# A change to a kernel

A Trainium2 kernel in Tile. Each change is traced through the code before it is run; then its result is given, and at the end why.

## The inputs

From the reference program:

~~~python
D_MODEL = 2048
BATCH = 1
SEQ = 128
DEPTH = 2
DEC_BATCH = 1
DEC_SEQ = 128
PAST_LEN = 128
GRID_W = 64
N_MIXERS = 2
N_HYENA = (DEPTH + 1) // 2
N_RET = DEPTH // 2
D_FF = 4 * D_MODEL
EPS = 1e-6
HYENA_ORDER = 2
FILTER_BANDS = 16
FILTER_EMB = 1 + 2 * FILTER_BANDS
FILTER_WIDTH = 64
DECAY_FAST_PCT = 0.3
DECAY_SLOW_PCT = 1.5
DECAY_TARGET = 1e-2
MIN_DECAY = math.log(DECAY_TARGET) / DECAY_SLOW_PCT
MAX_DECAY = math.log(DECAY_TARGET) / DECAY_FAST_PCT
RET_HEADS = 8
RET_DK = D_MODEL // RET_HEADS
RET_DV = 2 * D_MODEL // RET_HEADS
RET_CHUNK = 128
ROPE_BASE = 10000.0
kernel_name = "hyena_retnet_prefix_dit_step"
~~~

The reference program's inputs, by name, type and shape:

~~~text
x_prompt: float32 [1, 128, 2048]
x_sample: float32 [1, 128, 2048]
state_ret: float32 [1, 1, 2, 8, 256, 512]
c: float32 [1, 2048]
c_ctx: float32 [2048]
w_ada: float32 [2, 2048, 12288]
b_ada: float32 [2, 12288]
norm_g: float32 [2, 2, 2048]
final_g: float32 [2048]
hy_w_in: float32 [1, 2048, 6144]
hy_b_in: float32 [1, 6144]
hy_conv_w: float32 [1, 3, 6144]
hy_conv_b: float32 [1, 6144]
hy_f_w1: float32 [1, 33, 64]
hy_f_b1: float32 [1, 64]
hy_f_w2: float32 [1, 64, 64]
hy_f_b2: float32 [1, 64]
hy_f_w3: float32 [1, 64, 64]
hy_f_b3: float32 [1, 64]
hy_f_freq: float32 [1, 3, 64]
hy_f_wout: float32 [1, 64, 8192]
hy_f_skip: float32 [1, 2, 2048]
hy_w_out: float32 [1, 2048, 2048]
hy_b_out: float32 [1, 2048]
ret_w_qkvg: float32 [1, 2048, 12288]
ret_decay: float32 [1, 2, 8]
ret_gn_g: float32 [1, 4096]
ret_w_o: float32 [1, 4096, 2048]
mlp_w1: float32 [2, 2048, 8192]
mlp_w2: float32 [2, 8192, 2048]
~~~

## The kernel

This version passes the check below. Parts that the changes do not touch are left out, as marked.

~~~python
import math
from collections import deque
from contextlib import ExitStack
import numpy as np
import concourse.bass as bass
import concourse.tile as tile
from concourse import mybir
from concourse._compat import with_exitstack
F32 = mybir.dt.float32
F32R = mybir.dt.float32r
AF = mybir.ActivationFunctionType
ALU = mybir.AluOpType
PSUM = bass.MemoryType.PSUM
P = 128
D = 2048
KT = 16
EPS = 1e-6
LOOK = 3
NRAW = 5
LEAD = 3
FILL = 3
NORM_SEQ = ("a0 c a1 a2 s c a3 s c w a4 s c a5 s c".split(), "a6 s w w c a7 s c s c s w".split())
FIRST = 6
FIRST_AT = 21
LAST = 3
PI_SAFE = 3.1415925
_COLS = {}
_n = 0
for _name, _cnt in (("b_in", 48), ("taps", 144), ("conv_b", 48), ("b_out", 16), ("norm_g", 64),
                    ("final_g", 16), ("gn_g", 32), ("b_ada", 192), ("c", 32), ("decay", 16), ("t", 1)):
    _COLS[_name] = (_n, _cnt)
    _n += _cnt
NCOL = _n
_HC = {"ident": 0, "ones": 128, "C": 256, "nS": 384, "C1": 512, "S": 640, "Ci": 768, "nSi": 896}
NHC = 1024
_RC = {"cos": 0, "sin": 128, "q0": 256, "q1": 384, "kcol": 512, "dpos": 514, "dneg": 642, "mlow": 770, "mup": 898}
NRC = 1026
NRK = 514
class _Late:
    pool = None
    def tile(self, *a, **k):
        return self.pool.tile(*a, **k)
@with_exitstack
def hybrid_trunk_kernel(ctx: ExitStack, tc, a):
    nc = tc.nc
    V, S, T, G = nc.vector, nc.scalar, nc.tensor, nc.gpsimd
    ctx.enter_context(tc.manual_schedule())
    per = ctx.enter_context(tc.tile_pool(name="per", bufs=1))
    rawp = ctx.enter_context(tc.tile_pool(name="raw", bufs=NRAW))
    splp = ctx.enter_context(tc.tile_pool(name="spl", bufs=LOOK + 1))
    hp = ctx.enter_context(tc.tile_pool(name="hp", bufs=8))
    nrm = ctx.enter_context(tc.tile_pool(name="nrm", bufs=1))
    adap = ctx.enter_context(tc.tile_pool(name="adap", bufs=1))
    pacc = ctx.enter_context(tc.tile_pool(name="pacc", bufs=3, space=PSUM))
    pside = ctx.enter_context(tc.tile_pool(name="pside", bufs=5, space=PSUM))
    cols = per.tile([P, NCOL], F32, name="cols")
    nc.sync.dma_start(out=cols, in_=a["cols"])
    hc = [per.tile([P, 256], F32, name="hc"), None]
    xT = [per.tile([P, 2, 256], F32, name=f"xT{i}") for i in range(8)]
    def col(name, i, n=1):
        o = _COLS[name][0] + i
        return cols[:, o:o + n]
    def hcm(name):
        o = _HC[name]
        return hc[0][:, o:o + 128] if o < 256 else hc[1][:, o - 256:o - 128]
    def x_of(j):
        return xT[j // 2][:, j % 2, :]
    eps = per.tile([P, 1], F32, name="eps")
    V.memset(eps, EPS)
    kcol = per.tile([P, 2], F32, name="kcol")
    cact = per.tile([P, KT, 2], F32, name="cact")
    cpad = per.tile([P, KT, 32], F32, name="cpad")
    V.memset(cpad, 0.0)
    sel = per.tile([P, 2, 32], F32, name="sel")
# ... lines 75 to 77 left out
    modT = [per.tile([P, 6, KT, 2], F32, name=f"mod{l}") for l in range(2)]
    Amod = [per.tile([P, 2, KT, 2], F32, name=f"amod{l}") for l in range(2)]
    gbo = per.tile([P, KT, 2], F32, name="gbo")
    plan = []
    loads = []
    sums = deque()
# ... lines 84 to 89 left out
    def key(u):
        if u[0] != "w":
            return u[1:5]
        return (u[1], u[2]) if u[1] in halved else u[1]
    def close_plan():
        seen = set()
        for u in plan:
            if u is None:
                continue
            k = key(u)
            uses[k] = uses.get(k, 0) + 1
            if k not in seen:
                seen.add(k)
                if u[0] != "w":
                    src = a["w_ada"][k]
                else:
                    src = a[u[1][0]][u[1][1:]]
                    if u[1] in halved:
                        src = src[:, 1024 * u[2]:1024 * u[2] + 1024]
                loads.append((k, src))
    def dma_more():
        while stream["dma"] < len(loads) and stream["live"] < NRAW:
            k, src = loads[stream["dma"]]
            t = rawp.tile([P, 2048], F32, tag="raw", name="raw")
            nc.sync.dma_start(out=t[:, 0:src.shape[-1]], in_=src)
            raws[k] = t
            stream["dma"] += 1
            stream["live"] += 1
    def used(k):
        uses[k] -= 1
        if uses[k] == 0:
            del raws[k]
            stream["live"] -= 1
            dma_more()
    def ada_finish(l, v, half, ps):
        ks = slice(8 * half, 8 * half + 8)
        tr = nrm.tile([P, 8, 32], F32, tag="adatr", name="adatr")
        V.transpose(out=tr.rearrange("p k m -> p (k m)"), in_=ps)
# ... lines 128 to 142 left out
    def add_bias_out(j):
        x = x_of(j)
        for r in range(2):
            S.activation(out=x[:, r * 128:(r + 1) * 128], in_=x[:, r * 128:(r + 1) * 128], func=AF.Identity,
                         bias=gbo[:, j, r:r + 1], scale=1.0)
    def ada_state_of(u):
        k = u[1:4]
        if k not in ada_state:
            left = sum(1 for w in plan if w is not None and w[0] != "w" and w[1:4] == k)
            ada_state[k] = {"left": left, "started": False}
        st_ = ada_state[k]
        st_["left"] -= 1
        return st_
    def ada_mm(st_, lhsT, rhs, last):
        if "ps" not in st_:
            st_["ps"] = pside.tile([P, 256], F32, tag="s", name="ada_ps")
        for c in range(4):
            T.matmul(st_["ps"][32 * c:32 * c + 32, :], lhsT, rhs[:, 256 * c:256 * c + 256],
                     start=not st_["started"], stop=last, tile_position=(0, 32 * c))
        st_["started"] = True
# ... lines 163 to 168 left out
            def run():
                if red.pop("todo", None):
                    ada_reduce(u, st_)
# ... lines 172 to 175 left out
    def ada_reduce(u, st_):
        for r in range(2):
            ada_mm(st_, sel[:, r, :], st_["acc"][:, r], r == 1)
        ada_finish(*u[1:4], st_["ps"])
    def ada_pe(u):
        st_ = ada_state_of(u)
        w = raws[u[1:5]].rearrange("p (k c) -> p k c", k=2)
        for k in range(2):
            ada_mm(st_, cpad[:, 2 * u[4] + k, :], w[:, k], k == 1 and st_["left"] == 0 and "acc" not in st_)
        used(u[1:5])
        ada_done(u, st_)
    def ada_dve(u):
# ... lines 188 to 191 left out
        if "acc" not in st_:
            while sums:
                sums.popleft()()
            st_["acc"] = adap.tile([P, 2, 1024], F32, tag="adaacc", name="adaacc")
        acc = st_["acc"][:, r]
# ... lines 197 to 204 left out
    def consume():
# ... lines 206 to 221 left out
        wh = splp.tile([P, 8, 128], F32R, tag="wh", name="wh")
        wl = splp.tile([P, 8, 128], F32R, tag="wl", name="wl")
        whf = wh.rearrange("p k c -> p (k c)")
        S.copy(whf, src)
        V.tensor_tensor(out=wl.rearrange("p k c -> p (k c)"), in0=src, in1=whf.bitcast(F32), op=ALU.subtract)
# ... lines 227 to 232 left out
    clock = {"step": 0, "seq": 0}
    def flush(every=False):
        n = len(pending)
        while pending and (n or every):
            n -= 1
            more = pending.popleft()()
            if callable(more):
                pending.append(more)
    def at(delay, f):
        clock["seq"] += 1
        side.append((clock["step"] + delay, clock["seq"], f))
        side.sort(key=lambda e: e[:2])
    def run_one():
        side.pop(0)[2]()
    def tick():
        clock["step"] += 1
        while side and side[0][0] <= clock["step"]:
            run_one()
    def drain_side():
        while side:
            run_one()
    def order(n, n_half, lead=LEAD):
        lead = min(lead, n) if n_half > 1 else 0
        return ([(t, h) for h in range(n_half) for t in range(lead)]
                + [(t, h) for t in range(lead, n) for h in range(n_half)])
    def products(acc, w, x, first, last):
        wh, wl = w
        T.matmul(acc, wh, x[:, 0:256], start=first, stop=False)
        T.matmul(acc, wh, x[:, 256:512], start=False, stop=False)
        T.matmul(acc, wl, x[:, 0:256], start=False, stop=last)
    def next_w():
        while not ready:
            consume()
        return ready.popleft()[1:]
    def gemm(act, n_half, evacs, mid=None, first=None, clear=None):
        accs, opens = {}, {}
        todo = order(len(evacs), n_half, FIRST if first else LEAD)
        def open_acc(t):
            opens.setdefault(t, True)
            if first is None or t >= FIRST:
                accs[t] = pacc.tile([P, 256], F32, tag="acc", name="acc")
            elif t < FIRST // 2:
                bank = pacc.tile([P, 512], F32, tag="acc", name="acc2")
                clear(bank)
                accs[t], accs[t + FIRST // 2] = bank[:, 0:256], bank[:, 256:512]
                opens[t] = opens[t + FIRST // 2] = False
        def done(t):
            pending.append(lambda ev=evacs[t], acc=accs.pop(t): ev(acc))
        def step(t, hf):
            if hf == 0:
                open_acc(t)
            wh, wl = next_w()
            for k in range(8):
                products(accs[t], (wh[:, k, :], wl[:, k, :]), act(hf * 8 + k),
                         hf == 0 and k == 0 and opens[t], hf == n_half - 1 and k == 7)
            top_up()
            flush()
            if hf == n_half - 1:
                if t - FIRST // 2 in accs:
                    done(t - FIRST // 2)
                done(t)
            tick()
        def group(hf):
            ws_ = [(t, next_w()) for t in range(LEAD)]
            if hf == 0:
                for t, _ in ws_:
                    open_acc(t)
            for k in range(8):
                for t, (wh, wl) in ws_:
                    products(accs[t], (wh[:, k, :], wl[:, k, :]), act(hf * 8 + k), hf == 0 and k == 0,
                             hf == n_half - 1 and k == 7 and clear is None)
        if first is not None:
            for t, hf in todo[:FIRST]:
                first(t)
                step(t, hf)
            mid()
            group(1)
            top_up()
            todo = todo[FIRST + LEAD:]
        elif mid is not None:
            todo = todo[LEAD:]
            group(0)
            mid()
            group(1)
            for t in range(LEAD):
                done(t)
                flush()
                if len(ready) < LOOK:
                    consume()
                tick()
            todo = todo[LEAD:]
        for t, hf in todo:
            step(t, hf)
    def gemm_v(act, ev):
        accs = [pacc.tile([P, 512], F32, tag="acc", name="accv") for _ in range(2)]
        for i in range(8):
            while not ready:
                consume()
            _, wh, wl = ready.popleft()
            wh, wl = (w.rearrange("p (k c) n -> p k (c n)", k=2) for w in (wh, wl))
            for k in range(2):
                x = act(2 * i + k)
                first, last = i == 0 and k == 0, i == 7 and k == 1
                for r in range(2):
                    hi, lo = (x[:, o + r * 128:o + (r + 1) * 128] for o in (0, 256))
                    T.matmul(accs[r], hi, wh[:, k, :], start=first, stop=False)
                    T.matmul(accs[r], hi, wl[:, k, :], start=False, stop=False)
                    T.matmul(accs[r], lo, wh[:, k, :], start=False, stop=last)
            top_up()
            flush()
            if i == 7:
                pending.append(lambda: ev(accs))
            tick()
    def fill():
        if stream["unit"] < len(plan) and plan[stream["unit"]] is not None and plan[stream["unit"]][0] == "ap":
            consume()
    def top_up():
        while len(ready) < stream["look"] and consume():
            pass
    sq_acc = [None]
    def warm(func):
        t = nrm.tile([P, 1], F32, tag="warm", name="warm")
        S.activation(out=t, in_=eps, func=func)
    def residual(l, vec, j, acc, last):
        x = x_of(j)
        for r in range(2):
            V.scalar_tensor_tensor(out=x[:, r * 128:(r + 1) * 128], in0=acc[:, r * 128:(r + 1) * 128],
                                   scalar=modT[l][:, vec, j, r:r + 1], in1=x[:, r * 128:(r + 1) * 128],
                                   op0=ALU.mult, op1=ALU.add)
        if last:
            square(j)
    def square(j):
        if j == 0:
            sq_acc[0] = nrm.tile([P, 256], F32, tag="sqacc", name="sqacc")
            S.activation(out=sq_acc[0], in_=x_of(0), func=AF.Square)
            return
        sq = nrm.tile([P, 256], F32, tag="sq", name="sq")
        if j == 15:
            V.tensor_tensor(out=sq, in0=x_of(j), in1=x_of(j), op=ALU.mult)
        else:
            S.activation(out=sq, in_=x_of(j), func=AF.Square)
        if j < 15:
            V.tensor_tensor(out=sq_acc[0], in0=sq_acc[0], in1=sq, op=ALU.add)
        else:
            sq_acc.append(sq)
    def rstd_a():
        ps = pside.tile([P, 2], F32, tag="s", name="ms_ps")
        sqs = [sq_acc[0], sq_acc.pop()]
        for r in range(2):
            for i, sq in enumerate(sqs):
                T.matmul(ps[:, r:r + 1], sq[:, r * 128:(r + 1) * 128], hcm("ones")[:, 0:1],
                         start=(i == 0), stop=(i == 1))
        rt = nrm.tile([P, 2], F32, tag="rt", name="rt")
        S.activation(out=rt, in_=ps, func=AF.Sqrt, bias=eps)
        V.reciprocal(rt, rt)
        dg = nrm.tile([P, 2, 128], F32, tag="dg", name="dg")
# ... lines 389 to 392 left out
    def rstd_b(dg):
        rp = pside.tile([P, 256], F32, tag="s", name="rstd_ps")
        T.matmul(rp, hcm("ones"), dg.rearrange("p r t -> p (r t)"), start=True, stop=True)
        return rp
    def rstd_of():
        return rstd_b(rstd_a())
    def norm_mod(l, h, pool):
        fill()
        dg = rstd_a()
        fill()
        rstd = rstd_b(dg)
        for _ in range(FILL):
            fill()
        tiles = []
        norm_tiles(l, h, rstd, pool, NORM_SEQ[0], tiles)
        def mid():
            norm_tiles(l, h, rstd, pool, NORM_SEQ[1], tiles)
        return (lambda k: tiles[k // 2][:, k % 2, :]), mid
    def norm_tiles(l, h, rstd, nt, seq, tiles, small=False):
        def stage_a(i):
            t = h32 = nt.tile([P, 2, 256], F32, tag="nt", name="nt") if small else \
                nt.tile([P, 2, 512], F32, tag="u", name="nt")[:, :, 0:256]
            V.tensor_tensor(out=t, in0=xT[i], in1=rstd.unsqueeze(1).broadcast_to([P, 2, 256]), op=ALU.mult)
            for k in range(2):
                kt = 2 * i + k
                for r in range(2):
                    sc, sh = Amod[l][:, h, kt, r:r + 1], modT[l][:, 3 * h, kt, r:r + 1]
                    o, x = h32[:, k, r * 128:(r + 1) * 128], t[:, k, r * 128:(r + 1) * 128]
                    if (k, r) != (1, 1):
                        S.activation(out=o, in_=x, func=AF.Identity, scale=sc, bias=sh)
                    else:
                        V.tensor_scalar(out=o, in0=x, scalar1=sc, scalar2=sh, op0=ALU.mult, op1=ALU.add)
            return h32
        def stage_c(h32):
            ht = hp.tile([P, 2, 512], F32R, tag="h", name="ht")
            S.copy(ht[:, :, 0:256], h32)
            return h32, ht
        def stage_s(h32, ht):
            V.tensor_tensor(out=ht[:, :, 256:512], in0=h32, in1=ht[:, :, 0:256].bitcast(F32), op=ALU.subtract)
            tiles.append(ht)
# ... lines 433 to 441 left out
    def split_to(dst, src):
        S.copy(dst[:, 0:256], src)
        return lambda: V.tensor_tensor(out=dst[:, 256:512], in0=src, in1=dst[:, 0:256].bitcast(F32), op=ALU.subtract)
    hy_in = []
    for b in range(8):
        hy_in += [part * 16 + 2 * b + i for part in range(3) for i in range(2)]
    def ws(name, idx, n, n_half):
        return [("w",) + idx(t, h) for t, h in order(n, n_half)]
    def full(name, *lead):
        return lambda t, h: ((name,) + lead + (t,), h)
    def weave(main, extra, head=0, tail=0):
        span, m = main[head:len(main) - tail], len(extra)
        out, j = main[:head], 0
        n, i = sum(u[1][0] != "w_o" for u in span), 0
        for u in span:
            out.append(u)
            i += u[1][0] != "w_o"
            while j < m and (j + 1) * n <= (i + 1) * m:
                out.append(extra[j])
                j += 1
        return out + extra[j:] + main[len(main) - tail:]
    def ada(l, vs, n_pe, lead=0):
        out = []
        for half in range(2):
            for v in vs:
                for i in range(8):
                    if (i + 1) * n_pe // 8 > i * n_pe // 8 or (half == 0 and v == vs[0] and i < lead):
                        out.append(("ap", l, v, half, i))
                    else:
                        out += [("ad", l, v, half, i, k, r) for k in range(2) for r in range(2)]
                if n_pe < 8:
                    out += [None] * 4
        return out
    def mlp_plan(l):
        out = []
        for q in range(4):
            out += ws("w1", lambda t, h: (("w1", l, 16 * q + t), h), 16, 2)
            out += ws("w2", lambda t, h: (("w2", l, q, t), h), 16, 2)
        return out
    def wo_plan(g):
        return [("w", ("w_o", g, t // 2), t % 2) for t in range(16)]
    ret_plan = [[], []]
    for h in range(8):
        for lo, n in ((0, 4), (4, 4), (8, 4)):
            if lo == 4:
                ret_plan[h > 2] += [("w", ("w_qkvg", h, 4 + i // 2), i % 2) for i in range(8)]
            else:
                ret_plan[h > 2] += ws("w_qkvg", lambda t, hf: (("w_qkvg", h, lo + t), hf), n, 2)
        if h in (2, 4, 7):
            ret_plan[1] += wo_plan(h // 2 - 1)
    ret_plan[1] += wo_plan(3)
    halved.update(("hy_w_in", hy_in[t]) for t in range(FIRST))
    first = [("w", ("hy_w_in", hy_in[t]), h) for t, h in order(48, 2, FIRST)]
    start = ada(0, (0, 1), 8)
    n = 0
    for i, u in enumerate(start):
        if i == len(start) - LAST:
            plan += first[n:FIRST + LEAD]
            n = FIRST
        plan.append(u)
        while n < min(FIRST, (i - FIRST_AT) // 2 + 2):
            plan.append(first[n])
            n += 1
    plan += weave(first[FIRST + LEAD:] + ws("hy_w_out", full("hy_w_out"), 16, 2), ada(0, (2, 3, 4), 5), 8, 24)
    for main, extra, tail in ((mlp_plan(0), ada(0, (5,), 0, FILL) + ada(1, (0, 1), 0), 16),
                              (ret_plan[0], ada(1, (2,), 4, FILL), 8), (ret_plan[1], ada(1, (3, 4), 0), 16),
                              (mlp_plan(1), ada(1, (5,), 0, FILL), 48)):
        n = FILL if main is not ret_plan[1] else 0
        halved.update(u[1] for u in main[:LEAD if n else 0])
        plan += main[:LEAD if n else 0] + extra[:n] + weave(main[LEAD if n else 0:], extra[n:], 8 if n else 0, tail)
    close_plan()
    lg = per.tile([P, 16], F32, name="lg")
    kdec = per.tile([P, 16], F32, name="kdec")
    def log_decays():
        e = [nrm.tile([P, 16], F32, name=f"lge{i}") for i in range(4)]
        dec = col("decay", 0, 16)
        S.activation(out=e[0], in_=dec, func=AF.Abs)
        S.activation(out=e[0], in_=e[0], func=AF.Exp, scale=-1.0)
        V.tensor_scalar(out=e[1], in0=e[0], scalar1=2.0, scalar2=None, op0=ALU.add)
        V.reciprocal(e[1], e[1])
        V.tensor_tensor(out=e[1], in0=e[1], in1=e[0], op=ALU.mult)
        V.tensor_tensor(out=e[2], in0=e[1], in1=e[1], op=ALU.mult)
        V.memset(e[3], 1.0 / 19.0)
        for m in range(8, -1, -1):
            V.tensor_tensor(out=e[3], in0=e[3], in1=e[2], op=ALU.mult)
            V.tensor_scalar(out=e[3], in0=e[3], scalar1=1.0 / (2 * m + 1), scalar2=None, op0=ALU.add)
        V.tensor_tensor(out=e[3], in0=e[3], in1=e[1], op=ALU.mult)
        V.tensor_scalar(out=e[0], in0=dec, scalar1=0.0, scalar2=None, op0=ALU.min)
        V.scalar_tensor_tensor(out=lg, in0=e[3], scalar=-2.0, in1=e[0], op0=ALU.mult, op1=ALU.add)
        for d in range(2):
            S.activation(out=kdec[:, 8 * d:8 * d + 8], in_=lg[:, 8 * d:8 * d + 8], func=AF.Exp,
                         scale=kcol[:, d:d + 1])
    with ExitStack() as hy:
        up = hy.enter_context(tc.tile_pool(name="hy_u", bufs=8))
        hyc = hy.enter_context(tc.tile_pool(name="hy_c", bufs=1))
        hc[1] = hyc.tile([P, NHC - 256], F32, name="hc1")
        spec = [up.tile([P, 2, 2, 256], F32, tag="u", name="spec") for _ in range(8)]
        fls = ExitStack()
        fl = fls.enter_context(tc.tile_pool(name="flt", bufs=1))
        fs = fl.tile([P, 326], F32, name="fs")
        nc.sync.dma_start(out=fs[0:64, :], in_=a["fsmall"][:, 0:326])
        win = fl.tile([P, D], F32, name="win")
        nc.sync.dma_start(out=win[0:1, :], in_=a["deltas"])
        h3 = fl.tile([P, 128], F32, name="h3")
        S.dma_start(out=h3[64:65, :], in_=a["fsmall"][0:1, 326:454])
        S.dma_start(out=hc[0], in_=a["hc"][:, 0:256])
        fts, wfs = {}, {}
        blocks = [(b, o) for b in range(8) for o in range(2)]
        def wload(i):
            if i < 16:
                b, o = blocks[i]
                wfs[b, o] = fl.tile([P, 512], F32, tag="wf", name="wf", bufs=3)
                nc.gpsimd.dma_start(out=wfs[b, o][0:65, :], in_=a["f_wout"][:, o, b])
# ... lines 555 to 559 left out
        G.dma_start(out=kcol, in_=a["rc"][:, _RC["kcol"]:_RC["kcol"] + 2])
        S.activation(out=cact.rearrange("p k r -> p (k r)"), in_=col("c", 0, 32), func=AF.Silu)
        V.tensor_copy(cpad[:, :, 0:2], cact)
        row1 = fl.tile([P, 2 * P], F32, name="row1")
        V.memset(row1[0:1, 0:P], 1.0)
        V.memset(row1[0:1, P:], 0.0)
        fb = fl.tile([P, 3], F32, name="fb")
# ... lines 567 to 570 left out
        V.tensor_tensor(out=fb[0:64], in0=freq, in1=fbias, op=ALU.mult)
        hcur = [featT]
        def sin_layer(i):
            ps = pside.tile([P, 512], F32, tag="s", name="f_ps")
            T.matmul(ps[0:64, 0:128], wmat[i], hcur[0], start=True, stop=True)
            arg = fl.tile([P, 128], F32, tag="arg", name="arg")
            S.activation(out=arg[0:64], in_=ps[0:64, 0:128], func=AF.Identity, scale=freq[:, i:i + 1],
                         bias=fb[0:64, i:i + 1])
            n = fl.tile([P, 128], F32, tag="nn", name="nn")
# ... lines 580 to 590 left out
            dst = h3 if i == 2 else fl.tile([P, 128], F32, tag=f"hf{i}", name="hf")
            S.activation(out=dst[0:64], in_=arg[0:64], func=AF.Sin)
            hcur[0] = dst[0:65] if i == 2 else dst[0:64]
        def window(q):
            ps = pside.tile([P, 512], F32, tag="s", name="f_ps")
            T.matmul(ps, row1[0:1, 0:P], win[0:1, 512 * q:512 * q + 512], start=True, stop=True)
            S.activation(out=win[:, 512 * q:512 * q + 512], in_=ps, func=AF.Exp, scale=col("t", 0))
        def filt_a(b, o):
            wf = wfs.pop((b, o))
            ps = pside.tile([P, 512], F32, tag="s", name="f_ps")
            T.matmul(ps, h3[0:65, :], wf[0:65, :], start=True, stop=True)
            ft = fl.tile([P, 2, 256], F32, tag="ft", name="ft", bufs=2)
            V.tensor_tensor(out=ft, in0=ps.rearrange("p (d c) -> p d c", d=2),
                            in1=win[:, 256 * b:256 * b + 256].unsqueeze(1).broadcast_to([P, 2, 256]),
                            op=ALU.mult)
            return ft
        def filt_b(b, o, ft):
            ps = pside.tile([P, 2, 256], F32, tag="s", name="k_ps")
            T.matmul(ps[:, 0, :], hcm("C"), ft[:, 0, :], start=True, stop=False)
            T.matmul(ps[:, 0, :], hcm("C1"), ft[:, 1, :], start=False, stop=True)
            T.matmul(ps[:, 1, :], hcm("nS"), ft[:, 0, :], start=True, stop=False)
            T.matmul(ps[:, 1, :], hcm("S"), ft[:, 1, :], start=False, stop=True)
            S.copy(spec[b][:, o], ps)
        rs0 = {}
        def fstep(i):
            wload(i + 2)
            fts[i] = filt_a(*blocks[i])
            if i >= 1:
                filt_b(*blocks[i - 1], fts.pop(i - 1))
        def rstd0():
            rs0["r"] = rstd_b(rs0["d"])
            keep = fl.tile([P, 256], F32, name="rstd0")
            V.tensor_copy(keep, rs0["r"])
            rs0["r"] = keep
        h0 = []
        es = ExitStack()
        nt = es.enter_context(tc.tile_pool(name="nt0", bufs=4))
# ... lines 628 to 630 left out
        def filters(n=1):
            for _ in range(n):
                for f in steps:
                    f()
                    break
# ... lines 636 to 658 left out
        def clear_bank(bank):
            T.matmul(bank, row1[0:1, P:], win[0:1, 0:512], start=True, stop=False)
# ... lines 661 to 674 left out
        def mid0():
            consume()
            stream["look"] = LOOK
            warm(AF.Sqrt)
            es.close()
            fls.close()
            hs.pool = hy.enter_context(tc.tile_pool(name="hy_s", bufs=1))
            for i in range(NPJ):
                t = hs.tile([P, 2, 130], F32, name=f"pj{i}")
                G.memset(t[:, :, 0:1], 0.0)
                G.memset(t[:, :, 129:130], 0.0)
                pjs.append(t)
        hs = _Late()
        NPJ = 6
# ... lines 689 to 691 left out
        def hy_evac(b, part, i, acc, idx):
            n = part * 16 + 2 * b + i
            if part == 0 and i == 0:
                xbs[b] = hs.tile([P, 3, 2, 2, 128], F32, tag="xb", name="xb", bufs=2)
            pj = pjs[idx % NPJ]
            S.activation(out=pj[:, :, 1:129], in_=acc.rearrange("p (r t) -> p r t", r=2), func=AF.Identity,
                         bias=col("b_in", n), scale=1.0)
            dst = xbs[b][:, part, i]
            t0 = hs.tile([P, 2, 128], F32, tag="cv", name="cv", bufs=2)
            S.activation(out=t0, in_=pj[:, :, 1:129], func=AF.Identity, scale=col("taps", 48 + n),
                         bias=col("conv_b", n))
            V.scalar_tensor_tensor(out=t0, in0=pj[:, :, 0:128], scalar=col("taps", n), in1=t0,
                                   op0=ALU.mult, op1=ALU.add)
            V.scalar_tensor_tensor(out=dst, in0=pj[:, :, 2:130], scalar=col("taps", 96 + n), in1=t0,
                                   op0=ALU.mult, op1=ALU.add)
            if part == 0 and i == 1:
                hy_queue(b)
        def hy_queue(b):
            xb = xbs[b]
            st = {"src": xb[:, 0]}
            def tr():
                ps = pside.tile([P, 2, 2, 128], F32, tag="s", name="vt_ps")
                for r in range(2):
                    for i in range(2):
                        T.transpose(ps[:, r, i, :], st["src"][:, i, r, :], hcm("ident"))
                vt = hs.tile([P, 512], F32, tag="vt", name="vt", bufs=1)
                S.copy(vt, ps.rearrange("p r i t -> p (r i t)"))
                st["vt"] = vt
            def fwd(o):
                ua = pside.tile([P, 2, 256], F32, tag="s", name="ua")
                ub = pside.tile([P, 2, 256], F32, tag="s", name="ub")
                T.matmul(ua.rearrange("p r c -> p (r c)"), hcm("C"), st["vt"], start=True, stop=True)
                T.matmul(ub.rearrange("p r c -> p (r c)"), hcm("nS"), st["vt"], start=True, stop=True)
                ka, kb = (spec[b][:, o, s].unsqueeze(1).broadcast_to([P, 2, 256]) for s in range(2))
                m = [hs.tile([P, 2, 256], F32, tag=f"m{q}", name="m") for q in range(3)]
                V.tensor_tensor(out=m[0], in0=ua, in1=ka, op=ALU.mult)
                V.tensor_tensor(out=m[1], in0=ub, in1=kb, op=ALU.mult)
                V.tensor_tensor(out=m[0], in0=m[0], in1=m[1], op=ALU.subtract)
                V.tensor_tensor(out=m[1], in0=ua, in1=kb, op=ALU.mult)
                V.tensor_tensor(out=m[2], in0=ub, in1=ka, op=ALU.mult)
                V.tensor_tensor(out=m[1], in0=m[1], in1=m[2], op=ALU.add)
                st["y"] = (m[0], m[1])
            def inv(o):
                ps = pside.tile([P, 2, 2, 128], F32, tag="s", name="y_ps")
                ya, yb = st["y"]
                for i in range(2):
                    for r in range(2):
                        T.matmul(ps[:, i, r, :], ya[:, r, 128 * i:128 * i + 128], hcm("Ci"), start=True, stop=False)
                        T.matmul(ps[:, i, r, :], yb[:, r, 128 * i:128 * i + 128], hcm("nSi"), start=False, stop=True)
                z = hs.tile([P, 2, 2, 128], F32, tag="z", name="z", bufs=1)
                V.tensor_tensor(out=z, in0=ps, in1=xb[:, 1 + o], op=ALU.mult)
                st["src"] = z
            def fin():
                z = up.tile([P, 2, 512], F32R, tag="u", name="zt")
                src = st["src"].rearrange("p i r t -> p i (r t)")
                S.copy(z[:, :, 0:256], src)
                V.tensor_tensor(out=z[:, :, 256:512], in0=src, in1=z[:, :, 0:256].bitcast(F32), op=ALU.subtract)
                zt[b] = z
            for delay, f in ((2, tr), (3, lambda: fwd(0)), (6, lambda: inv(0)), (8, tr), (9, lambda: fwd(1)),
                             (12, lambda: (inv(1), fin()))):
                at(delay, f)
        evs = []
        for b in range(8):
            for part in range(3):
                for i in range(2):
                    idx = len(evs)
                    evs.append(lambda acc, b=b, part=part, i=i, idx=idx: hy_evac(b, part, i, acc, idx))
        gemm(lambda k: h0[k // 2][:, k % 2, :], 2, evs, mid0, ahead, clear_bank)
        def out_evac(j, acc):
            residual(0, 2, j, acc, True)
        def zact(k):
            while k // 2 not in zt:
                run_one()
            return zt[k // 2][:, k % 2, :]
        gemm(zact, 2, [lambda acc, j=j: out_evac(j, acc) for j in range(16)])
        flush(True)
    def mlp(l):
        with ExitStack() as es:
            up = es.enter_context(tc.tile_pool(name=f"mlp_u{l}", bufs=9))
            act, mid = norm_mod(l, 1, up)
            ms = es.enter_context(tc.tile_pool(name=f"mlp_s{l}", bufs=2))
            ma = es.enter_context(tc.tile_pool(name=f"mlp_m{l}", bufs=1))
            mT = [ma.tile([P, 2, 256], F32, name=f"mT{i}") for i in range(8)]
            for q in range(4):
                us = {}
                def evac(j, acc):
                    if j // 2 not in us:
                        us[j // 2] = up.tile([P, 2, 512], F32R, tag="u", name="ut")
                    r = ms.tile([P, 256], F32, tag="r", name="r")
                    S.activation(out=r, in_=acc, func=AF.Relu)
                    u = ms.tile([P, 256], F32, tag="uu", name="uu")
                    S.activation(out=u, in_=r, func=AF.Square)
                    return split_to(us[j // 2][:, j % 2], u)
                def evac2(j, acc):
                    m = mT[j // 2][:, j % 2]
                    if q == 0:
                        S.copy(m, acc)
                    else:
                        V.tensor_tensor(out=m, in0=m, in1=acc, op=ALU.add)
                    if q == 3:
                        residual(l, 5, j, m, True)
                        if l == 1:
                            S.activation(out=x_of(j), in_=x_of(j), func=AF.Copy, scale=col("final_g", j))
                gemm(act, 2, [lambda acc, j=j: evac(j, acc) for j in range(16)], mid)
                mid = None
                gemm(lambda k: us[k // 2][:, k % 2, :], 2, [lambda acc, j=j: evac2(j, acc) for j in range(16)])
                flush(True)
            drain_side()
    at(40, log_decays)
    mlp(0)
    with ExitStack() as es:
        up = es.enter_context(tc.tile_pool(name="ret_u", bufs=6))
        act, mid = norm_mod(1, 0, up)
        rs = es.enter_context(tc.tile_pool(name="ret_s", bufs=1))
        rc = rs.tile([P, NRK], F32, name="rc")
        nc.gpsimd.dma_start(out=rc, in_=a["rc"][:, 0:NRK])
        def rcm(name, n=128):
            return rc[:, _RC[name]:_RC[name] + n]
        dm = rs.tile([P, 8, 128], F32, name="dm")
        rm = up.tile([P, 1024], F32, tag="u", name="rm")
        nc.gpsimd.dma_start(out=rm[:, 0:512], in_=a["rc"][:, NRK:NRC])
        def decay_mask(h):
            dt_ = up.tile([P, 1024], F32, tag="u", name="dmt")
            t = [dt_[:, 128 * d:128 * d + 128] for d in range(2)]
            for d in range(2):
                S.activation(out=t[d], in_=rm[:, 128 * d:128 * d + 128], func=AF.Exp,
                             scale=lg[:, 8 * d + h:8 * d + h + 1])
                V.tensor_tensor(out=t[d], in0=t[d], in1=rm[:, 256 + 128 * d:384 + 128 * d], op=ALU.mult)
            V.tensor_tensor(out=dm[:, h], in0=t[0], in1=t[1], op=ALU.add)
        for h in range(8):
            at(2 + h, lambda h=h: decay_mask(h))
        hd = {}
        yts = {}
        qdec = {}
        def q_decays(h):
            qdec[h] = rs.tile([P, 2, 2, 128], F32, tag="qdec", name="qdec")
            for g in range(2):
                for d in range(2):
                    S.activation(out=qdec[h][:, g, d], in_=rcm("q0" if d == 0 else "q1"), func=AF.Exp,
                                 scale=lg[:, 8 * d + h + g:8 * d + h + g + 1])
        def load_state(h, d):
            t = rs.tile([P, 2, 512], F32, tag="st", name="st")
            nc.gpsimd.dma_start(out=t, in_=a["state"][h, :, d].rearrange("p (q v) -> p q v", q=2))
            hd[h]["state", d] = t
        def qk_evac(h, j, acc):
            if j == 0:
                hd[h] = {"qk": rs.tile([P, 2, 2, 256], F32, tag="qk", name="qk"),
                         "vt": rs.tile([P, 2, 512], F32, tag="vt", name="vt"),
                         "sg": rs.tile([P, 4, 256], F32, tag="sg", name="sg")}
            qk = hd[h]["qk"]
            if j < 2:
                S.activation(out=qk[:, 0, j], in_=acc, func=AF.Copy, scale=0.0625)
            else:
                S.copy(qk[:, 1, j - 2], acc)
            if j == 3:
                rotary(hd[h])
                at(2, lambda: scores(h))
                at(3, lambda: ktr(h))
                at(4, lambda: (q_decays(h) if h % 2 == 0 else None, q_scaled(h)))
        def v_evac(h, accs):
            for r in range(2):
                S.copy(hd[h]["vt"][:, r], accs[r])
            load_state(h, 0)
            at(2, lambda: newstate(h, 0))
            at(3, lambda: yout(h, 0))
            at(4, lambda: newstate(h, 1))
            at(5, lambda: yout(h, 1))
            at(6, lambda: yinter(h, 0))
            at(8, lambda: yinter(h, 1))
            at(10, lambda: ynorm(h))
            at(12, lambda: ytr(h, 0))
            at(14, lambda: ytr(h, 1))
        def g_evac(h, j, acc):
            S.activation(out=hd[h]["sg"][:, j], in_=acc, func=AF.Silu)
        def rotary(s):
            qk = s["qk"]
            x0, x1 = qk[:, :, 0, 128:256], qk[:, :, 1, 128:256]
            c, sn = (rcm(n).unsqueeze(1).broadcast_to([P, 2, 128]) for n in ("cos", "sin"))
            m = [rs.tile([P, 2, 128], F32, tag=f"rt{i}", name="rt") for i in range(3)]
            V.tensor_tensor(out=m[0], in0=x0, in1=c, op=ALU.mult)
            V.tensor_tensor(out=m[1], in0=x1, in1=sn, op=ALU.mult)
            V.tensor_tensor(out=m[2], in0=x0, in1=sn, op=ALU.mult)
            V.tensor_tensor(out=x0, in0=m[0], in1=m[1], op=ALU.subtract)
            V.tensor_tensor(out=m[1], in0=x1, in1=c, op=ALU.mult)
            V.tensor_tensor(out=x1, in0=m[2], in1=m[1], op=ALU.add)
        def scores(h):
            s = hd[h]
            qk = s["qk"]
            ps = pside.tile([P, 256], F32, tag="s", name="s_ps")
            for r in range(2):
                for q in range(2):
                    T.matmul(ps[:, r * 128:(r + 1) * 128], qk[:, 0, q, r * 128:(r + 1) * 128],
                             qk[:, 1, q, r * 128:(r + 1) * 128], start=(q == 0), stop=(q == 1))
            sd = rs.tile([P, 2, 128], F32, tag="sd", name="sd")
            V.tensor_tensor(out=sd, in0=ps.rearrange("p (r i) -> p r i", r=2),
                            in1=dm[:, h].unsqueeze(1).broadcast_to([P, 2, 128]), op=ALU.mult)
            s["sd"] = sd
        def q_scaled(h):
            s = hd[h]
            qd = rs.tile([P, 2, 2, 128], F32, tag="qd", name="qd")
            for d in range(2):
                V.tensor_tensor(out=qd[:, d], in0=s["qk"][:, 1, :, 128:256],
                                in1=qdec[h - h % 2][:, h % 2, d].unsqueeze(1).broadcast_to([P, 2, 128]), op=ALU.mult)
            s["qd"] = qd
        def ktr(h):
            s = hd[h]
            ps = pside.tile([P, 256], F32, tag="s", name="kt_ps")
            for q in range(2):
                T.transpose(ps[:, 128 * q:128 * q + 128], s["qk"][:, 0, q, 0:128], hcm("ident"))
            kd = rs.tile([P, 2, 256], F32, tag="kd", name="kd")
            for d in range(2):
                S.activation(out=kd[:, d], in_=ps, func=AF.Copy, scale=kdec[:, 8 * d + h:8 * d + h + 1])
            s["kd"] = kd
        def newstate(h, d):
            s = hd[h]
            for q in range(2):
                ps = pside.tile([P, 512], F32, tag="s", name="ns_ps")
                T.matmul(ps, s["kd"][:, d, 128 * q:128 * q + 128], s["vt"][:, 0, :], start=True, stop=True)
                so = rs.tile([P, 512], F32, tag="so", name="so", bufs=2)
                S.copy(so, ps)
                S.dma_start(out=a["new_state"][h, d, q], in_=so)
        def yout(h, r):
            s = hd[h]
            s["y", r] = pside.tile([P, 512], F32, tag="s", name="y_ps")
            T.matmul(s["y", r], s["sd"][:, r, :], s["vt"][:, r, :], start=True, stop=(r == 0))
            ystats(h, r) if r == 0 else None
        def yinter(h, d):
            s = hd[h]
            for q in range(2):
                T.matmul(s["y", 1], s["qd"][:, d, q, :], s["state", d][:, q, :], start=False, stop=(d == 1 and q == 1))
            if d == 0:
                load_state(h, 1)
            else:
                ystats(h, 1)
        def ystats(h, r):
            s = hd[h]
            if r == 0:
                s["mv"] = rs.tile([P, 2, 2], F32, tag="mv", name="mv", bufs=2)
            bs = rs.tile([P, 6], F32, tag="bs", name="bs", bufs=2)
            V.bn_stats(out=bs, in_=s["y", r])
            V.bn_aggr(out=s["mv"][:, r], in_=bs)
        def ynorm(h):
            s = hd[h]
            mv = s["mv"]
            rv = rs.tile([P, 2], F32, tag="rv", name="rv", bufs=2)
            S.activation(out=rv, in_=mv[:, :, 1], func=AF.Sqrt, bias=eps)
            V.reciprocal(rv, rv)
            mr = rs.tile([P, 2], F32, tag="mr", name="mr", bufs=2)
            V.scalar_tensor_tensor(out=mr, in0=mv[:, :, 0], scalar=-1.0, in1=rv, op0=ALU.mult, op1=ALU.mult)
            s["yn"] = rs.tile([P, 2, 512], F32, tag="yn", name="yn")
            for r in range(2):
                S.activation(out=s["yn"][:, r], in_=s["y", r], func=AF.Identity, scale=rv[:, r:r + 1],
                             bias=mr[:, r:r + 1])
        def ytr(h, half):
            s = hd[h]
            ps = pside.tile([P, 2, 2, 128], F32, tag="s", name="yt_ps")
            for i in range(2):
                for r in range(2):
                    jv = 2 * half + i
                    T.transpose(ps[:, i, r, :], s["yn"][:, r, 128 * jv:128 * jv + 128], hcm("ident"))
            yt = hp.tile([P, 2, 512], F32R, tag="h", name="yt") if h == 7 else \
                up.tile([P, 2, 512], F32R, tag="u", name="yt")
            for i in range(2):
                jv = 2 * half + i
                o = rs.tile([P, 256], F32, tag=f"rt{i}", name="o")
                V.scalar_tensor_tensor(out=o, in0=ps[:, i].rearrange("p r t -> p (r t)"),
                                       scalar=col("gn_g", 4 * h + jv), in1=s["sg"][:, jv], op0=ALU.mult, op1=ALU.mult)
                S.copy(yt[:, i, 0:256], o)
                at(1, lambda yt=yt, i=i, o=o: V.tensor_tensor(
                    out=yt[:, i, 256:512], in0=o, in1=yt[:, i, 0:256].bitcast(F32), op=ALU.subtract))
            at(1, lambda: yts.update({2 * h + half: yt}))
        def wo(g):
            def yact(k):
                while 4 * g + k // 2 not in yts:
                    run_one()
                return yts[4 * g + k // 2][:, k % 2, :]
            gemm(yact, 1, [lambda acc, j=j: residual(1, 2, j, acc, g == 3) for j in range(16)])
        for h in range(8):
            gemm(act, 2, [lambda acc, h=h, j=j: qk_evac(h, j, acc) for j in range(4)], mid if h == 0 else None)
            gemm_v(act, lambda accs, h=h: v_evac(h, accs))
            gemm(act, 2, [lambda acc, h=h, j=j: g_evac(h, j, acc) for j in range(4)])
            if h in (2, 4, 7):
# ... lines 974 to 979 left out
    with tc.tile_pool(name="fin", bufs=4) as fp:
        for i in range(8):
            o = fp.tile([P, 2, 256], F32, tag="o", name="o")
            V.tensor_tensor(out=o, in0=xT[i], in1=rstd.unsqueeze(1).broadcast_to([P, 2, 256]), op=ALU.mult)
            (nc.sync if i % 2 else S).dma_start(
                out=a["y"][:, 512 * i:512 * i + 512].rearrange("p (k n) -> p k n", k=2), in_=o)
def _consts():
# ... lines 987 to 990 left out
    c, s = np.cos(ang), np.sin(ang)
    c1 = c.copy()
    c1[0] = 0.0
    for k, m in (("ident", np.eye(128)), ("ones", np.full((128, 128), 1.0 / D)), ("C", c), ("nS", -s), ("C1", c1),
                 ("S", s), ("Ci", c.T / 128.0), ("nSi", -s.T / 128.0)):
        hc[:, _HC[k]:_HC[k] + 128] = m
    rc = np.zeros((128, NRC), f)
    rows, colsp = np.floor(n / 64), np.mod(n, 64)
    inv = (10000.0 ** (-np.arange(64, dtype=np.float32) / np.float32(64))).astype(f)
    ra = np.concatenate([rows.astype(f)[:, None] * inv, colsp.astype(f)[:, None] * inv], axis=-1)
    diff = n[None, :] - n[:, None]
    for k, m in (("cos", np.cos(ra.astype(np.float64)).T), ("sin", np.sin(ra.astype(np.float64)).T),
                 ("dpos", np.maximum(diff, 0)), ("dneg", np.maximum(-diff, 0)), ("mlow", diff >= 0),
# ... lines 1004 to 1016 left out
    return hc, rc, feat, deltas[None, :], -t[:, None]
def _tiles(w, kc):
    k, n = w.shape
    return w.reshape(k // (128 * kc), kc, 128, n // 128, 128).transpose(0, 3, 2, 1, 4).reshape(
        k // (128 * kc), n // 128, 128, kc * 128)
def _colv(v):
    return np.asarray(v).reshape(-1, 128).T
# ... lines 1024 to 1066 left out
_OUTS = {"y": (128, 4096), "new_state": (8, 2, 2, 128, 512)}
def kernel(**inputs):
# ... lines 1069 to 1072 left out
    a = {n: nc.dram_tensor(n, v.shape, mybir.dt.from_np(v.dtype), kind="ExternalInput").ap() for n, v in arrays.items()}
    for n, s in _OUTS.items():
        a[n] = nc.dram_tensor(n, s, F32, kind="ExternalOutput").ap()
# ... lines 1076 to 1082 left out
~~~

## The check

Each version is built for the chip and then run in the instruction-level simulator with its race detector on. The run must end, and the outputs must be finite and agree with the reference within bounds. A version can fail by a data race, a semaphore race, a deadlock, NaN or inf, wrong values, a read of memory that it has not written, or a refusal by the build. The simulator fills memory that was never written with NaN and refuses most reads of bytes that still belong to an earlier tile. Tile gives a tile its slot at its first write; tiles of one tag take their slots in the order in which the code first writes them, while other ready work may be reordered; a deadlock over slots is found when the kernel is built.

## Change 1, to the kernel above

~~~diff
--- before.py
+++ after.py
@@ -19,6 +19,12 @@
 NRAW = 5
 LEAD = 3
 FILL = 3
+NACC = 5
+N_HY = 5
+N_RET = 1
+N_R34 = 3
+TAIL_RET = 8
+TAIL_HY = 16
 NORM_SEQ = ("a0 c a1 a2 s c a3 s c w a4 s c a5 s c".split(), "a6 s w w c a7 s c s c s w".split())
 FIRST = 6
 FIRST_AT = 21
@@ -51,8 +57,8 @@
     hp = ctx.enter_context(tc.tile_pool(name="hp", bufs=8))
     nrm = ctx.enter_context(tc.tile_pool(name="nrm", bufs=1))
     adap = ctx.enter_context(tc.tile_pool(name="adap", bufs=1))
-    pacc = ctx.enter_context(tc.tile_pool(name="pacc", bufs=3, space=PSUM))
-    pside = ctx.enter_context(tc.tile_pool(name="pside", bufs=5, space=PSUM))
+    pacc = ctx.enter_context(tc.tile_pool(name="pacc", bufs=NACC, space=PSUM))
+    pside = ctx.enter_context(tc.tile_pool(name="pside", bufs=8 - NACC, space=PSUM))
     cols = per.tile([P, NCOL], F32, name="cols")
     nc.sync.dma_start(out=cols, in_=a["cols"])
     hc = [per.tile([P, 256], F32, name="hc"), None]
@@ -502,9 +508,9 @@
         while n < min(FIRST, (i - FIRST_AT) // 2 + 2):
             plan.append(first[n])
             n += 1
-    plan += weave(first[FIRST + LEAD:] + ws("hy_w_out", full("hy_w_out"), 16, 2), ada(0, (2, 3, 4), 5), 8, 24)
+    plan += weave(first[FIRST + LEAD:] + ws("hy_w_out", full("hy_w_out"), 16, 2), ada(0, (2, 3, 4), N_HY), 8, TAIL_HY)
     for main, extra, tail in ((mlp_plan(0), ada(0, (5,), 0, FILL) + ada(1, (0, 1), 0), 16),
-                              (ret_plan[0], ada(1, (2,), 4, FILL), 8), (ret_plan[1], ada(1, (3, 4), 0), 16),
+                              (ret_plan[0], ada(1, (2,), N_RET, FILL), TAIL_RET), (ret_plan[1], ada(1, (3, 4), N_R34), 16),
                               (mlp_plan(1), ada(1, (5,), 0, FILL), 48)):
         n = FILL if main is not ret_plan[1] else 0
         halved.update(u[1] for u in main[:LEAD if n else 0])
@@ -836,7 +842,6 @@
         def qk_evac(h, j, acc):
             if j == 0:
                 hd[h] = {"qk": rs.tile([P, 2, 2, 256], F32, tag="qk", name="qk"),
-                         "vt": rs.tile([P, 2, 512], F32, tag="vt", name="vt"),
                          "sg": rs.tile([P, 4, 256], F32, tag="sg", name="sg")}
             qk = hd[h]["qk"]
             if j < 2:
@@ -849,8 +854,12 @@
                 at(3, lambda: ktr(h))
                 at(4, lambda: (q_decays(h) if h % 2 == 0 else None, q_scaled(h)))
         def v_evac(h, accs):
+            s = hd[h]
+            s["vh"] = rs.tile([P, 2, 512], F32R, tag="vh", name="vh")
+            s["vl"] = rs.tile([P, 2, 512], F32R, tag="vl", name="vl")
             for r in range(2):
-                S.copy(hd[h]["vt"][:, r], accs[r])
+                S.copy(s["vh"][:, r], accs[r])
+                V.tensor_tensor(out=s["vl"][:, r], in0=accs[r], in1=s["vh"][:, r].bitcast(F32), op=ALU.subtract)
             load_state(h, 0)
             at(2, lambda: newstate(h, 0))
             at(3, lambda: yout(h, 0))
@@ -882,10 +891,13 @@
                 for q in range(2):
                     T.matmul(ps[:, r * 128:(r + 1) * 128], qk[:, 0, q, r * 128:(r + 1) * 128],
                              qk[:, 1, q, r * 128:(r + 1) * 128], start=(q == 0), stop=(q == 1))
-            sd = rs.tile([P, 2, 128], F32, tag="sd", name="sd")
+            sd = rs.tile([P, 2, 128], F32, tag="rt0", name="sd")
             V.tensor_tensor(out=sd, in0=ps.rearrange("p (r i) -> p r i", r=2),
                             in1=dm[:, h].unsqueeze(1).broadcast_to([P, 2, 128]), op=ALU.mult)
-            s["sd"] = sd
+            s["sdh"] = rs.tile([P, 2, 128], F32R, tag="sdh", name="sdh")
+            s["sdl"] = rs.tile([P, 2, 128], F32R, tag="sdl", name="sdl")
+            S.copy(s["sdh"], sd)
+            V.tensor_tensor(out=s["sdl"], in0=sd, in1=s["sdh"].bitcast(F32), op=ALU.subtract)
         def q_scaled(h):
             s = hd[h]
             qd = rs.tile([P, 2, 2, 128], F32, tag="qd", name="qd")
@@ -898,22 +910,30 @@
             ps = pside.tile([P, 256], F32, tag="s", name="kt_ps")
             for q in range(2):
                 T.transpose(ps[:, 128 * q:128 * q + 128], s["qk"][:, 0, q, 0:128], hcm("ident"))
-            kd = rs.tile([P, 2, 256], F32, tag="kd", name="kd")
+            s["kdh"] = rs.tile([P, 2, 256], F32R, tag="kdh", name="kdh")
+            s["kdl"] = rs.tile([P, 2, 256], F32R, tag="kdl", name="kdl")
             for d in range(2):
-                S.activation(out=kd[:, d], in_=ps, func=AF.Copy, scale=kdec[:, 8 * d + h:8 * d + h + 1])
-            s["kd"] = kd
+                kc = kdec[:, 8 * d + h:8 * d + h + 1]
+                S.activation(out=s["kdh"][:, d], in_=ps, func=AF.Copy, scale=kc)
+                V.scalar_tensor_tensor(out=s["kdl"][:, d], in0=ps, scalar=kc, in1=s["kdh"][:, d].bitcast(F32),
+                                       op0=ALU.mult, op1=ALU.subtract)
+        def three(ps, wh, wl, xh, xl, stop=True):
+            T.matmul(ps, wh, xh, start=True, stop=False)
+            T.matmul(ps, wh, xl, start=False, stop=False)
+            T.matmul(ps, wl, xh, start=False, stop=stop)
         def newstate(h, d):
             s = hd[h]
             for q in range(2):
                 ps = pside.tile([P, 512], F32, tag="s", name="ns_ps")
-                T.matmul(ps, s["kd"][:, d, 128 * q:128 * q + 128], s["vt"][:, 0, :], start=True, stop=True)
+                kh, kl = (s[n][:, d, 128 * q:128 * q + 128] for n in ("kdh", "kdl"))
+                three(ps, kh, kl, s["vh"][:, 0, :], s["vl"][:, 0, :])
                 so = rs.tile([P, 512], F32, tag="so", name="so", bufs=2)
                 S.copy(so, ps)
                 S.dma_start(out=a["new_state"][h, d, q], in_=so)
         def yout(h, r):
             s = hd[h]
             s["y", r] = pside.tile([P, 512], F32, tag="s", name="y_ps")
-            T.matmul(s["y", r], s["sd"][:, r, :], s["vt"][:, r, :], start=True, stop=(r == 0))
+            three(s["y", r], s["sdh"][:, r, :], s["sdl"][:, r, :], s["vh"][:, r, :], s["vl"][:, r, :], r == 0)
             ystats(h, r) if r == 0 else None
         def yinter(h, d):
             s = hd[h]
@@ -938,7 +958,7 @@
             V.reciprocal(rv, rv)
             mr = rs.tile([P, 2], F32, tag="mr", name="mr", bufs=2)
             V.scalar_tensor_tensor(out=mr, in0=mv[:, :, 0], scalar=-1.0, in1=rv, op0=ALU.mult, op1=ALU.mult)
-            s["yn"] = rs.tile([P, 2, 512], F32, tag="yn", name="yn")
+            s["yn"] = rs.tile([P, 2, 512], F32R, tag="vl", name="yn").bitcast(F32)
             for r in range(2):
                 S.activation(out=s["yn"][:, r], in_=s["y", r], func=AF.Identity, scale=rv[:, r:r + 1],
                              bias=mr[:, r:r + 1])
~~~

### Trace

1. The diff, hunk by hunk.
 - Constants: `NACC`, `N_HY`, `N_RET`, `N_R34`, `TAIL_RET`, `TAIL_HY`.
 - PSUM pools: `pacc` 3 to 5 slots, `pside` 5 to 3, still 8 banks.
 - Plan: the hyena weave tail goes 24 to 16 with n_pe still 5. `ada(1,(2,))` goes n_pe 4 to 1, tail still 8. `ada(1,(3,4))` goes 0 to 3.
 - `vt` is dropped; `vh` and `vl` (F32R, [P,2,512]) are written in `v_evac`.
 - `sd` moves to tag `rt0`; `sdh` and `sdl` are new.
 - `kd` becomes `kdh` and `kdl`. `three` is new, with three matmuls in `newstate` and `yout`.
 - `yn` takes tag `vl` as an F32R tile, bitcast to F32.

2. Clock of one retention head. Let c be the clock when `qk_evac(h,3)` is flushed, in `gemm_v` trip i=0.
 - `scores` runs at c+2, `ktr` at c+3, `q_scaled` at c+4.
 - `gemm_v` has 8 trips, so `v_evac` is flushed at c+8.
 - Then `newstate(h,0)` c+10, `yout(h,0)` c+11, `newstate(h,1)` c+12, `yout(h,1)` c+13, `yinter` c+14 and c+16, `ynorm` c+18, `ytr` c+20 and c+22.
 - The g gemm ends at c+16 and the next qk gemm at c+24, where the next `rotary` runs. The next `v_evac` is at c+32. A `wo` in between only adds 16 ticks.

3. Do three `pside` slots deadlock in retention? `y,0` is held c+11 to c+18 and `y,1` c+13 to c+18. `ada_ps` can be held for a whole group, now in `ret_plan[1]` too, since n_pe=3 makes i=2, 5 and 7 `ap` units.
 - At c+12 the live tiles are `y,0`, `ada_ps` and one `ns_ps`: three. The second `ns_ps` reuses the first's slot after `S.copy(so, ps)`, earlier in code.
 - From c+13 the live tiles are `y,0`, `y,1` and `ada_ps`: three.
 - Up to `ynorm` the printed side functions take no further tile: `yinter` writes `s["y", 1]`, and the next `scores` is at c+26. `ytr` comes after `ynorm` has read both y tiles. The peak is exactly three.

4. Could a second `ada_ps` open while an older one awaits its reduce? With n_pe 1, 3 or 5, unit i=0 of a group is `ad`, apart from the lead groups. Its first call meets `if "acc" not in st_: while sums: sums.popleft()()`, which is visible and runs waiting reduces first. Every retention group also ends with an `ap` at i=7, so its reduce finds `"ps" in st_`. The lead groups open in `fill()`, at least 16 main units after the previous extra. The exact delay in `ada_done` is left out; even two open groups plus `ms_ps` would be three there.

5. Other phases with three slots.
 - `norm_mod`: `ada_ps`, then `ms_ps`, read by the Sqrt; then `rstd_ps`, kept through `mid`. The peak is two or three, with no y tiles live.
 - Hyena `fwd`: `ua`, `ub` and `ada_ps` make three, and the five products follow in the same function. `tr` and `inv` use one each.
 - Filters: `f_ps` is read in `filt_a` before `filt_b` opens `k_ps`; `rstd0` copies its tile out. Parts of `ahead` are left out. The printed takers fit.

6. `pacc` with five slots: `open_acc` creates three two-output banks for t<6, `gemm_v` two. More slots only relax waits. 5+3 slots of at most 2 KiB fill 8 banks exactly.

7. Does the later weave in hyena let a reader come before its writer? Each group has 5 `ap` + 3·4 `ad` + 4 None = 21 entries, 126 in six groups. Main is 87+32=119, and the span 119-8-16=95.
 - `residual(0, 2, j, ...)` for j≥8 needs group (v=2, half 1), whose last unit is extra number 80. It is placed at span trip 60, main position about 68. `hy_w_out` starts at main 87, so it is in time.
 - The last extras fall 16 main units before the end, ahead of `norm_mod(0,1)`, which reads v=3 and 4. The MLP plan already gives its own following norm that same distance.

8. Retention weaves. For `ada(1,(2,),1,3)`, half 0 has 4 `ap`, 16 `ad`, 4 None; half 1 has 1+28+4. That is 57, less 3 lead = 54 over a span of 53. All are placed before the last 8 units, and `wo(0)` comes after those. For `ada(1,(3,4),3)` there are 4·27=108 entries over 120 counted units, ending before `wo(3)`. Raw buffers: three open main tiles plus one `ad` tile leaves a fifth for the next key, so `NRAW` holds.

9. Shared tag `vl`. It is written at c+8 and last read by `yout(h,1)` at c+13. `yn` is written at c+18 and read by `ytr` up to c+22, and the next `vl` comes at c+32. Lifetimes do not cross in code order, so one slot suffices. Transposes read the F32 view that ACT wrote.

10. Shared tag `rt0`. The `o` of `ytr(h,1)` is read by the subtract at c+23. `rotary` uses `m[0]` at c+24 and `sd` lives only inside `scores` at c+26. For h=7 `scores` is long past when `ytr` runs. No overlap. `sdh`/`sdl` live c+2 to c+13 and `kdh`/`kdl` c+3 to c+12, against a 24-tick period.

11. PSUM reads by two engines. In `ktr`, ACT reads `ps` for d=1 while VectorE may still read it for d=0, in one bank. The Trainium skill's PSUM page says that even read with read collides. Tile orders any same-bank pair of two engines within one tensor, which covers this. In `v_evac` the subtract also depends on the copy's output `vh`. Each VectorE instruction has one PSUM tensor input.

12. Operands and arithmetic. `three` has F32R on both sides, with the high parts rounded by ACT and the low parts by VectorE, as `wh`/`wl` are. Width is 512 fp32, one bank. For r=1 it opens with start and leaves stop False; `yinter` continues with `start=False` in F32, in the same tile and bank with no other group there. The Trainium skill's PSUM rule makes those add onto set bits. Dropping low·low is a tiny loss, as in the GEMMs. No reader of `vt`, `kd` or `sd` by its old name remains.

13. SBUF in retention, bytes per partition.
 - `per`: 24672 (cols 2464, hc 1024, xT 16384, cpad 2048, mod 1536, the rest small). raw 40960, spl 32768, hp 32768, nrm 4416, adap 8192: 143776 in all.
 - `ret_u` 24576 gives 168352.
 - `ret_s`: rc 2080, dm 4096, qdec 2048, st 4096, qk 4096, sg 4096, rt0-2 3072, qd 2048, so 4096, small 256, and the new six 14336: 44320.
 - The total is 212672, against about 212,800, leaving under 200 bytes. The change adds 3072. A tile in a left-out line (75 to 77, `ada_finish`, `ada_dve`) could break this, but the printed tiles fit. Placing `sd` in `rt0` and `yn` in `vl` is what keeps it under.

14. Weighing. No printed line gives a fault. The riskiest new access is the first write of `s["y", 1]` with `y,0` and `ada_ps` held in three slots; it closes because `S.copy(so, ps)` has freed the third. Next is the margin of under 200 bytes, which rests on unseen lines. The forecast is a pass, with the refusal for space as the main alternative.

Verdict before the run: it passes the check (chance of passing: 80 in 100).

### Result

The version deadlocked.

~~~text
DeadlockException: Deadlock detected!
Tile vt_1599 (needed by I-1600, InstTensorCopy from kernel.py::724) is waiting for a slot of tag 'vt' (without tag= or offset=, a tile's tag is its name) of pool 'hy_s' (bufs=1); all of that tag's slots are held by vt_1555.
Tile ub_1602 (needed by I-1604, InstMatmult from kernel.py::730) is waiting for a slot of tag 's' of pool 'pside' (bufs=3); all of that tag's slots are held by ada_ps_1535, ua_1601, vt_ps_1594.
Tile raw_1683 (needed by I-1684, InstDMACopy from kernel.py::120) is waiting for a slot of tag 'raw' (without tag= or offset=, a tile's tag is its name) of pool 'raw' (bufs=5); all of that tag's slots are held by raw_1421, raw_1490, raw_1533, raw_1544, raw_1587.
If the tiles on a line above must be live at the same time, raise bufs= for their tag or give some of them another tag.
  line 1096, in kernel: with tile.TileContext(nc) as tc:
~~~

## Trying a fix

Of the three `pside` slots, `ada_ps_1535` and `ua_1601` hold two, and `vt_ps_1594` waits for copy I-1600. That copy needs `vt_1555`'s slot, whose reader I-1604 needs a slot for `ub_1602`: a cycle. The `raw` line is likely a consequence. Let block 0 queue at s, in `step(5, 1)`; block 1 queues at s+5. Block 0's second `tr` and block 1's `fwd(0)` then meet at s+8, the lower `seq` first. `NACC = 5` cut `pside` from five to three. A second `vt` alone leaves block 0's `fwd(1)` at s+9 holding `ua` and `ub` for `m0`, read by block 1's `inv(0)` only at s+11. Letting block 0 finish before block 1's `tr` at s+7 keeps the two chains apart; later blocks are 12 ticks apart, their chains spanning 10. Capping its delays cures `vt`, `m0` and `z` together without more SBUF.

~~~diff
--- before.py
+++ after.py
@@ -756,5 +756,5 @@
             for delay, f in ((2, tr), (3, lambda: fwd(0)), (6, lambda: inv(0)), (8, tr), (9, lambda: fwd(1)),
                              (12, lambda: (inv(1), fin()))):
-                at(delay, f)
+                at(delay if b else min(delay, 7), f)
         evs = []
         for b in range(8):
~~~

Block 0 runs at s+2, s+3, s+6 and s+7; equal clocks go by `seq`, so its `fin` precedes block 1's first `tr`. Each chain then needs at most `ua`, `ub` and `ada_ps`, exactly three slots. Its `xb` parts are all evacuated by s+1. No tile or byte is added. What remains is unrun code: retention also peaks at three slots and has under 200 bytes to spare, resting on left-out lines. That outweighs the risk of the patch. Chance of passing: 72 in 100.

The patched version passed the check.

The run confirms that capping block 0's delays breaks the ring, and that retention fits three slots within the check; the patched version was not run on a chip. No run tested the forecast ring over tags `m0` and `z` with a second `vt`, so it stays a reading of the code. The patch cures the fault and keeps `NACC = 5`. It gives up the overlap of block 0's later stages with block 1's chain.

## Why change 1 failed

The deciding rule comes from the stated check: tiles of one tag are first written in code order, and each tile that is live together with others needs its own slot. A PSUM tile stays live until its reader has run, and that reader may itself wait for the one slot of a `bufs=1` tag. Before the change, `pside` with `bufs=5` left a slot for `ub` when the two blocks crossed.

On a chip. The build stops while the instructions are being ordered, so no program exists and nothing reaches a chip.

The trace in hindsight. Step 5 went wrong: "Hyena `fwd`: `ua`, `ub` and `ada_ps` make three" and "`tr` and `inv` use one each." It assumed that one block's chain runs alone and that a `vt_ps` is gone before `fwd` opens its tiles. Step 2 traced the clock for a retention head, but no step did so for `hy_queue`. The printed `bufs=1` on `vt`, the delays 2, 3, 6, 8, 9, 12 and the sort by `(clock, seq)` show the clash.

The uneven spacing was printed too: tiles 0 to 5 all finish in the three single steps that follow `group(1)`, through `done(t - FIRST // 2)`. Step 14's "No printed line gives a fault" was therefore false: it ranked retention's `y,1` as the riskiest spot and overlooked the hyena phase; the patched version passes with that retention spot unchanged. One count was also off, without bearing on the result: `fwd` has four products, a subtract and an add, not five products.

To carry over. When a change cuts the slots of a shared PSUM tag, tabulate the delayed callbacks of every phase, including the irregular first blocks, and count a tile as live until a reader that may itself wait for a `bufs=1` slot has run.
